# A change to a kernel

A Trainium2 kernel in raw Bass. Each change is traced through the code before it is run; then its result is given, and at the end why.

## The inputs

From the reference program:

~~~python
D_MODEL = 2048
BATCH = 1
SEQ = 256
DEPTH = 1
CHUNK = 64
Q_BLOCK = 128
ROPE_THETA = 10000.0
EPS = 1e-6
DA_HEADS = 8
DA_HEAD_DIM = 128
DA_V_DIM = 2 * DA_HEAD_DIM
DA_QK_WIDTH = DA_HEADS * 2 * DA_HEAD_DIM
DA_WIDTH = DA_HEADS * DA_V_DIM
RW_HEAD_DIM = 64
RW_HEADS = D_MODEL // RW_HEAD_DIM
RW_WIDTH = RW_HEADS * RW_HEAD_DIM
RW_DECAY_RANK = max(32, int(round(math.sqrt(D_MODEL) * 1.8 / 32)) * 32)
RW_AAA_RANK = max(32, int(round(math.sqrt(D_MODEL) * 1.8 / 32)) * 32)
RW_GATE_RANK = max(32, int(round(0.6 * D_MODEL ** 0.8 / 32)) * 32)
RW_GN_EPS = 1e-5 * RW_HEAD_DIM
RW_TOTAL = 3 * RW_WIDTH + RW_DECAY_RANK + RW_AAA_RANK + RW_GATE_RANK
D_FF = -(-8 * D_MODEL // (3 * 256)) * 256
OFF_DA_Q = 0
OFF_DA_K = OFF_DA_Q + DA_QK_WIDTH
OFF_DA_V = OFF_DA_K + DA_QK_WIDTH
OFF_RW = OFF_DA_V + DA_WIDTH
OFF_GATE = OFF_RW + RW_TOTAL
N_IN = OFF_GATE + 2 * D_MODEL
HEAD_DIM = 64
S5_CH = D_MODEL // 4
S5_GROUP = 16
S5_NG = S5_CH // S5_GROUP
S5_P = 64
NSA_KV = 4
def setup_inputs(seed=0):
    out = dict(first_inputs(seed))
    for name, value in second_inputs(seed + 1).items():
        if name != "x":
            out[name + "_2"] = value
    return out
def setup_inputs(seed=0):
    import zlib
    import numpy as np
    out = dict(_drawn_inputs(seed))
    spreads = {}
    factors = {'b_gate': 8.0,
     'rw_w_up': 4.356,
     'rw_k_k': 8.106,
     'rw_ln_b': 8.0,
     's5_lambda_re_2': 64.0,
     's5_lambda_im_2': 64.0,
     's5_log_dt_2': 64.0,
     's5_b_re_2': 64.0,
     's5_b_im_2': 64.0,
     's5_c_re_2': 64.0,
     's5_c_im_2': 64.0,
     's5_b_glu_2': 64.0,
     'nsa_cmp_pos_2': 35.389,
     'rel_bias_2': 6.234,
     'ffn_conv_b_2': 34.545,
     'ln_g_2': 8.275,
     'ln_b_2': 8.452}
    for name, (base, spread) in spreads.items():
        noise = np.random.default_rng([zlib.crc32(name.encode()), seed]).standard_normal(out[name].shape)
        drawn = base * np.exp(spread * noise) if base else spread * noise
        out[name] = __import__('jax').numpy.asarray(drawn.astype(out[name].dtype))
    for name, factor in factors.items():
        out[name] = (out[name] * factor).astype(out[name].dtype)
    return out
~~~

## The kernel

This version passes the check below. Parts that the changes do not touch are left out, as marked.

~~~python
import math
from contextlib import ExitStack
import numpy as np
import concourse.bass as bass
from concourse import mybir
F32 = mybir.dt.float32
ALU = mybir.AluOpType
ACT = mybir.ActivationFunctionType
AX = mybir.AxisListType
P = 128
D = 2048
T = 256
DB = D // P
D_FF = 5632
FB = D_FF // P
DA_HEADS = 8
# ... lines 17 to 19 left out
RW_HEADS = 32
RW_TILES = RW_HEADS // 2
C = 64
# ... lines 23 to 31 left out
RING = 4
SLOT = 16 * 256
# ... lines 34 to 47 left out
        self.name, self.units, self.slots, self.blocks, self.layout = name, units, slots, blocks, layout
        self.slot, self.bank, self.store = slot, bank, store
def plan():
    slot = bank = store = 0
    out = {}
    for name, units, slots, blocks, layout in STAGES:
# ... lines 54 to 58 left out
PLAN, N_SLOTS, N_STORED = plan()
# ... lines 60 to 100 left out
    half = 64
# ... lines 102 to 122 left out
NSA_CONST_W = _at
# ... lines 124 to 142 left out
def build(nc, t_in, t_out):
    ctx = ExitStack()
    with ctx:
        def sb(name, shape):
            return ctx.enter_context(nc.sbuf_tensor(name, shape, F32))
# ... lines 148 to 150 left out
        def sem(name):
            if name not in sems:
                sems[name] = ctx.enter_context(nc.semaphore(name))
            return sems[name]
        ring = sb("weight_ring", [P, RING, SLOT])
        xT = sb("xT", [P, DB, T])
        hT = sb("hT", [P, DB, T])
        yT = sb("yT", [P, DB, T])
        ostage = sb("out_stage", [P, RING, 512])
# ... lines 160 to 163 left out
        psg = [ctx.enter_context(nc.psum_tensor(f"product_bank{i}", [P, 512], F32)) for i in range(4)]
# ... lines 165 to 174 left out
        def carve(*widths, at=0):
            out = []
            for w in widths:
                out.append(arena[:, at:at + w])
                at += w
            assert at <= ARENA, at
            return out
        units = scratch("units", [N_STORED, P, 512])
# ... lines 183 to 188 left out
        w_ready = [sem(f"weight_slot{s}_ready") for s in range(RING)]
        w_used = sem("weight_slots_used")
        bank_free = [sem(f"product_bank{s}_free") for s in range(4)]
        stored = [sem(f"out_stage{s}_stored") for s in range(RING)]
        def stream_weights(sp):
            for s in range(RING):
                sp.dma_start(ring[:, s, :], weights[s, :, :]).then_inc(w_ready[s], 16)
            turns = N_SLOTS // RING
            with sp.Fori(1, turns) as i:
                for s in range(RING):
                    g = sp.snap(i * RING + s)
                    used = sp.snap(i * RING + (s - RING + 1))
                    sp.wait_ge(w_used, used)
                    sp.dma_start(ring[:, s, :], weights[bass.ds(g, 1), :, :].rearrange("o p n -> p (o n)"))\
                        .then_inc(w_ready[s], 16)
# ... lines 204 to 209 stand in the diff
                if st.units % 4 or st.units // 4 - first < 2 or st.slots < 1:
                    for u in range(st.units):
# ... lines 212 to 219 left out
        def wait(eng, s, value):
            if not isinstance(value, int) or value > 0:
                eng.wait_ge(s, value)
        def products(pe, name, src, ready=None, count=1):
            st = PLAN[name]
            if ready:
                pe.wait_ge(sem(ready), count)
            per_slot = max(1, int(1 / st.slots))
            slots = int(max(1, st.slots))
            def unit(i, j):
                b = (st.bank + j) % 4
                bank = psg[b]
                wait(pe, bank_free[b], i + (st.bank + j) // 4)
                for n in range(slots):
                    q = st.slot + (j // per_slot) * slots + n
                    s = q % RING
                    if j % per_slot == 0:
                        pe.wait_ge(w_ready[s], 16 * slots * i + 16 * (q // RING + 1))
                    cols = 256 * per_slot
                    w = ring[:, s, 0:st.blocks * cols].rearrange("p (k n) -> p k n", n=cols)
                    w = w[:, :, (j % per_slot) * 256:(j % per_slot) * 256 + 256]
                    for half in range(2):
                        for k in range(st.blocks):
                            kk = n * st.blocks + k
                            if st.layout == "T":
                                lhs, rhs = w[:, k, half * P:half * P + P], src[:, kk, :]
                            else:
                                lhs, rhs = src[:, kk, half * P:half * P + P], w[:, k, :]
                            out = bank[:, half * T:half * T + T]
                            first = kk == 0 and (slots == 1 or half == 0)
                            mm = pe.matmul(out, lhs, rhs, start=first, stop=kk == slots * st.blocks - 1,
                                           skip_group_check=slots > 1)
# ... lines 252 to 257 stand in the diff
        def store_units(act, name):
            st = PLAN[name]
            def unit(i, j):
                b, o = (st.bank + j) % 4, (st.store + j) % RING
                unit_done(act, st, i, j)
                wait(act, stored[o], 16 * i + 16 * ((st.store + j) // RING))
                act.activation(ostage[:, o, :], psg[b][:, :], ACT.Copy).then_inc(bank_free[b], 1)
                act.wait_ge(bank_free[b], i + (st.bank + j) // 4 + 1)
                row = i * 4 + (st.store + j)
# ... lines 267 to 272 stand in the diff
            for o in range(RING):
                wait(eng, stored[o], 16 * ((end - o + RING - 1) // RING))
# ... lines 275 to 292 left out
        def rms_act(act, tag, src, ready=None):
# ... lines 294 to 305 left out
        def rms_dve(dve, tag, src, gain, dst, add_to=None, done=None):
# ... lines 307 to 351 left out
        def into_y(act, name):
            st = PLAN[name]
            def unit(i, j):
                b = (st.bank + j) % 4
                unit_done(act, st, i, j)
                act.activation(yT[:, 2 * j:2 * j + 2, :], psg[b][:, :].rearrange("p (h t) -> p h t", h=2),
                               ACT.Copy).then_inc(bank_free[b], 1)
# ... lines 359 to 362 left out
        (rw["wl"], rw["al"], rw["gl"], rw["pack"], rw["p"], rw["x"], rw["sg"], rw["a"], rw["g"], rw["kk"],
         rw["sq"], rw["nrm"], rw["cum"], rw["cumex"], rw["Pex"], rw["Pin"], rw["Pinv"], rw["kka"], rw["Bt"],
         rw["kp"], rw["Kt"], rw["AR"], rw["rk"], rw["bonus"], rw["rows"], rw["GB"], rw["GK"], rw["d"]) = carve(
            256, 256, 512, 2 * RW_PW, 2 * 3 * 257, 768, 256, 256, 256, 256,
            256, 256, 256, 256, 256, 256, 256, 256, 256,
            256, 256, 512, 256, 256, 768, 512, 512, 256, at=4096)
# ... lines 369 to 374 stand in the diff
        def rw1_pool(pool):
# ... lines 376 to 378 left out
            pool.dma_start(arena[:, 4096:4096 + 512], units[lo, :, :]).then_inc(sem("lora_loaded"), 16)
            pool.dma_start(rw["gl"], units[lo + 1, :, :]).then_inc(sem("lora_loaded"), 16)
            for b in range(RW_TILES):
                s = b % 2
                if b >= 2:
                    pool.wait_ge(sem("rw1_tile_done"), b - 1)
# ... lines 385 to 394 left out
        def rw1_dve(dve):
# ... lines 396 to 398 left out
            for n, (buf, mu) in enumerate([(rw["wl"], "mu_wl"), (rw["al"], "mu_al"),
# ... lines 400 to 405 left out
                last = dve.scalar_tensor_tensor(buf, rw["d"], misc(mu), buf, ALU.mult, ALU.add)
            last.then_inc(sem("lora_mixed"), 1)
            dve.wait_ge(sem("rw_prev_zero"), 1)
            dve.wait_ge(sem("lora_ready"), 1)
            def tile(i, s):
# ... lines 411 to 417 stand in the diff
                    dve.tensor_tensor(t, rwx[:, s, c, 0:256], rwx[:, s, c, 1:257], ALU.subtract)
                dve.drain()
                for c, (x, mu) in enumerate([(xr, "mu_r"), (xk, "mu_k"), (xv, "mu_v")]):
                    t = [rw["d"], rw["kka"], rw["kp"]][c]
# ... lines 422 to 427 stand in the diff
                dve.drain()
# ... lines 429 to 434 left out
                dve.wait_ge(sem("rw1_norm"), b1)
# ... lines 436 to 442 left out
                dve.wait_ge(sem("rw1_powers"), b1)
# ... lines 444 to 447 left out
                dve.tensor_tensor(ar[:, :, 1, :], v3(xr), v3(rw["Pin"]), ALU.mult)
# ... lines 449 to 454 stand in the diff
                m = const("gram_mask").unsqueeze(1).to_broadcast([P, 2, 128])
                for head in range(2):
                    for kind, dst in enumerate([rw["GB"], rw["GK"]]):
                        two = lambda v: v.rearrange("p (u n) -> p u n", u=2)
# ... lines 459 to 469 stand in the diff
            act.activation(rw["gl"], rw["gl"], ACT.Sigmoid).then_inc(sem("lora_ready"), 1)
            def keep_tile(i, s):
                b1 = 2 * i + s + 1
                act.wait_ge(sem("rw1_tile_done"), b1)
                act.wait_ge(sem("rw1_rows"), b1)
                row = 2 * i + s
                dst = keep[row, :, :] if isinstance(i, int) else keep[bass.ds(row, 1), :, :].rearrange("o p n -> p (o n)")
                for name, src in [("AR", rw["AR"]), ("rows", rw["rows"]), ("GK", rw["GK"]),
                                  ("bonus", rw["bonus"]), ("g", rw["g"]), ("PC", PC_out)]:
                    a, z = KEEP_AT[name]
                    act.dma_start(dst[:, a:z], src).then_inc(sem("rw1_keeps"), 16)
                a, z = KEEP_AT["GBR"]
                gb = rw["GB"].rearrange("p (u w t) -> p u w t", u=4, w=2)
                act.dma_start(dst[:, a:z].rearrange("p (u t) -> p u t", u=4), gb[:, :, 1, :]).then_inc(sem("rw1_keeps"), 16)
                for par in range(2):
                    base = 8 * row if isinstance(i, int) else 8 * row
                    src = gb[64 * par:64 * par + 64, :, 0, :]
                    lu = l_units.rearrange("(b u par) (s t) -> b par s u t", u=4, par=2, s=C)
# ... lines 488 to 497 stand in the diff
                act.wait_ge(sem("rw1_lora_g"), b1)
# ... lines 499 to 521 stand in the diff
                b1 = 2 * i + s + 1
                pe.wait_ge(sem(f"rw1_in{s}"), 64 * i + 64)
                if not (isinstance(i, int) and i == 0 and s == 0):
                    pe.wait_ge(sem("rw1_rows"), b1 - 1)
                    pe.wait_ge(sem("rw1_tile_done"), b1 - 1)
                    pe.wait_ge(sem("rw1_bonus"), b1 - 1)
                pe.matmul(pm[3][:, 0:256], rwp[0:LORA, s, 0:P], rw["wl"][0:LORA, :], start=True, stop=True)
                pe.matmul(pm[3][:, 256:512], rwp[0:LORA, s, P:2 * P], rw["al"][0:LORA, :], start=True, stop=True)\
                    .then_inc(sem("rw1_lora_w"), 1)
# ... lines 531 to 536 stand in the diff
                pe.wait_ge(sem("rw1_norm"), b1)
# ... lines 538 to 543 stand in the diff
                        n = 2 * q + half
                        if n == 4:
                            pe.wait_ge(sem("rw1_bonus"), b1)
                        out = pm[3][:, n * P:n * P + P] if n < 4 else pm[0][:, (n - 4) * P:(n - 4) * P + P]
                        mm = pe.transpose(out, src[:, half * P:half * P + P], const("identity"))
                mm.then_inc(sem("rw1_turned"), 1)
                for kind, src in enumerate([rw["Bt"], rw["Kt"]]):
                    for c in range(NCH):
                        for head in range(2):
                            j = slice(64 * head, 64 * head + 64)
                            u = 2 * kind + c // 2
                            mm = pe.matmul(pm[1 + head][64 * (c % 2):64 * (c % 2) + 64, u * 128:u * 128 + 128],
# ... lines 556 to 572 stand in the diff
            dve.drain()
            dve.memset(inv_M[:, 0:C * C:C + 1], 1.0)
            dve.wait_ge(sem("inv_in"), 16)
            dve.drain()
            for t in range(1, C):
                tmp = inv_tmp[:, 0:t * t].rearrange("p (c s) -> p c s", c=t)
                dve.tensor_tensor(tmp, M[:, 0:t, 0:t],
                                  L[:, 0:t, t:t + 1].rearrange("p s o -> p o s").to_broadcast([P, t, t]), ALU.mult)
# ... lines 581 to 586 stand in the diff
            act.dma_start(m_units, inv_M).then_inc(sem("inv_stored"), 16)
        GT = 4
# ... lines 589 to 592 left out
        obT = yT
        def kept(name, g):
            a, z = KEEP_AT[name]
# ... lines 596 to 601 stand in the diff
                for g in range(GT):
                    b = GT * n + g
# ... lines 604 to 610 left out
        def rw2_pe(pe):
            def group(n):
                pe.wait_ge(sem("rw2_in"), rw2_steps(n))
                for c in range(NCH):
# ... lines 615 to 621 left out
                    def by_rows(terms):
                        seen = set()
                        for rows in (0, 1):
                            if rows:
                                pe.drain()
                            for r, quadrant, out, lhs, rhs in terms:
                                if r == rows:
                                    last = pe.matmul(out, lhs, rhs, start=quadrant not in seen, stop=True,
# ... lines 630 to 633 left out
                    for g, head in heads:
                        h, j, u = 2 * g + head, slice(64 * head, 64 * head + 64), 2 * head + c // 2
                        out = pm[0][tb, h * 64:h * 64 + 64]
# ... lines 637 to 648 stand in the diff
                        out = pm[3][j, g * 64:g * 64 + 64]
                        pe.matmul(out, row(0, g, head), r2_U[tb, h * 64:h * 64 + 64], start=True, stop=False)
                        mm = pe.matmul(out, row(1, g, head), row(2, g, head), start=False, stop=True)
                    mm.then_inc(sem("rw2_S_sum"), 1)
# ... lines 653 to 655 left out
                    for g, head in heads:
                        h, j, u = 2 * g + head, slice(64 * head, 64 * head + 64), 2 * head + c // 2
                        out = pm[2][j, g * 64:g * 64 + 64]
                        terms.append((head, head, out, r2_S[j, g * 64:g * 64 + 64],
                                      kept("AR", g)[j, c * 128 + 64:c * 128 + 128]))
# ... lines 661 to 675 stand in the diff
                    k = NCH * n + c
# ... lines 677 to 698 stand in the diff
                if n:
# ... lines 700 to 713 left out
                for pair in range(GT // 2):
# ... lines 715 to 725 left out
                    for h in range(2):
# ... lines 727 to 732 left out
                        dve.tensor_tensor(d, d, kept("bonus", g), ALU.add)
# ... lines 734 to 745 stand in the diff
        LAM = small[:, 20:22]
        def da_pool(pool):
            stage_stored(pool, "v")
            for h in range(DA_HEADS):
                s = h % 2
# ... lines 751 to 761 stand in the diff
                h1 = 2 * i + s + 1
                pe.wait_ge(sem(f"da_in{s}"), 48 * i + 48)
# ... lines 764 to 779 stand in the diff
                    pe.matmul(pm[3][:, e * T:e * T + T], v[:, 0, e * P:e * P + P], da_pt[:, 0:256], start=True, stop=False)
# ... lines 781 to 795 stand in the diff
# ... lines 796 to 799 left out
            def head(i, s):
# ... lines 801 to 810 left out
# ... lines 811 to 816 stand in the diff
# ... lines 817 to 832 left out
                for qb, (a, z) in enumerate([(0, 256), (256, 384)]):
# ... lines 834 to 839 stand in the diff
                for e in range(2):
                    o = oaT[:, 2 * h + e, :] if isinstance(h, int) else \
                        arena[:, bass.ds(h * 512 + e * 256, 256)]
# ... lines 843 to 856 stand in the diff
                    for m in range(2):
                        n = 2 * qb + m
# ... lines 859 to 909 stand in the diff
            st = PLAN["ffn_in"]
            def unit(i, j):
# ... lines 912 to 916 left out
                act.activation(silu[:, j % 4, :], psg[b][:, 0:T], ACT.Silu).then_inc(sem("ffn_silu"), 1)
# ... lines 918 to 980 left out
        def s5_dve(dve):
# ... lines 982 to 1058 left out
            for i in range(ST):
# ... lines 1060 to 1081 left out
                S = s5_t[:, 3072 + 512 * (i % 2):3072 + 512 * (i % 2) + 512]
# ... lines 1083 to 1100 left out
        def s5_pe(pe):
# ... lines 1102 to 1110 left out
            for i in range(ST):
# ... lines 1112 to 1117 left out
                S = s5_t[:, 3072 + 512 * (i % 2):3072 + 512 * (i % 2) + 512]
# ... lines 1119 to 1164 left out
                pe.wait_ge(sem("attn_head_done"), SB_AT + h + 1)
# ... lines 1166 to 1177 left out
                act.activation(hT[r, 4 + b, :], pm[2][r, 0:256], ACT.Copy).then_inc(sem("attn_head_done"), 1)
# ... lines 1179 to 1193 left out
        NH, NG, NCMP = 16, 4, 15
        (n_q, n_kd, n_v, n_kcs, n_bias, n_BC, n_g, n_oc) = carve(2048, 2048, 1024, 2 * 1028, 768, 480, 96, NSA_CONST_W)
        at = 2048 + 2048 + 1024 + 2056 + 768 + 480 + 96 + NSA_CONST_W
# ... lines 1197 to 1210 left out
            pool.wait_ge(sem("attn_head_done"), SB_AT + SB_HEADS)
# ... lines 1212 to 1234 left out
                    pool.wait_ge(sem("attn_head_done"), NSA_AT_HEAD + h - 1)
# ... lines 1236 to 1298 left out
                pe.wait_ge(sem("attn_head_done"), NSA_AT_HEAD + h + 1)
# ... lines 1300 to 1332 left out
                act.activation(hT[r, 8 + b, :], pm[0][r, 0:256], ACT.Copy).then_inc(sem("attn_head_done"), 1)
# ... lines 1334 to 1409 left out
                pe.wait_ge(sem("attn_head_done"), XA_AT + h + 1)
# ... lines 1411 to 1421 left out
                act.activation(xoT[:, h, :], pm[2][:, 0:T], ACT.Copy).then_inc(sem("attn_head_done"), 1)
# ... lines 1423 to 1461 left out
        def conv_dve(dve):
# ... lines 1463 to 1466 left out
            def unit(i, j):
# ... lines 1468 to 1472 left out
                U, V = cvu[:, j % 4, :, :], cvt[:, j % 2, :, :]
# ... lines 1474 to 1479 left out
                for h in range(2):
                    last = dve.scalar_tensor_tensor(V[:, h, :], U[:, h, 0:256], col(h, 0), V[:, h, :], ALU.mult, ALU.add)
                dve.drain().then_inc(sem("conv_done"), 1)
                dve.nop().then_inc(sem("conv_read"), 1)
# ... lines 1484 to 1489 left out
            with dve.Fori(1, st.units // 4) as i:
                for j in range(4):
# ... lines 1492 to 1497 stand in the diff
        @block.gpsimd
        def _(pool):
# ... lines 1500 to 1507 stand in the diff
            sb_pool(pool)
# ... lines 1509 to 1515 left out
        def _(pe):
            pe.wait_ge(sem("consts_loaded"), 16)
# ... lines 1518 to 1531 stand in the diff
            products(pe, "ffn_in", hT, ready="ffn_in")
            products(pe, "ffn_out", fT, ready="ffn_ready")
# ... lines 1534 to 1553 left out
        def _(act):
# ... lines 1555 to 1566 stand in the diff
            rms_act(act, "ffn_pre", xT[:, :, :], ready="x_mixed")
# ... lines 1568 to 1585 left out
# ... lines 1586 to 1595 stand in the diff
            ffn_dve(dve)
            rms_dve(dve, "ffn_post", yT[:, :, :], "g_ffn_post", yT[:, :, :], add_to=xT[:, :, :], done="block1_done")
# ... lines 1598 to 1605 left out
def slots_of(w, blocks, cols=256):
    rows, n = w.shape
    parts = rows // (P * blocks)
# ... lines 1609 to 1620 left out
    parts = {n: slots_of(w[:, a:b], 16) for n, (a, b) in cols.items()}
# ... lines 1622 to 1667 left out
    lora, gate_cols = w_in[:, 12288:12736], w_in[:, 12736:16832]
    lora = np.concatenate([padded(lora[:, 0:96], P), padded(lora[:, 96:192], P), lora[:, 192:448]], 1)
    interleave = lambda w: np.stack([w[:, :D_FF].reshape(D, FB, P), w[:, D_FF:].reshape(D, FB, P)], 2).reshape(D, 2 * D_FF)
    parts = {
        "rkv": slots_of(rwkv, 16), "lora": slots_of(lora, 16),
        "qk": slots_of(np.concatenate([da_q, da_k], 1), 16), "v": slots_of(da_v, 16),
        "gates": slots_of(gate_cols, 16), "branch_a": slots_of(i["w_branch_a"][0], 16),
        "branch_b": slots_of(i["w_branch_b"][0], 16), "out": slots_of(i["w_out"][0], 16),
        "ffn_in": slots_of(interleave(i["w_ffn_in"][0]), 16), "ffn_out": slots_of(i["w_ffn_out"][0], 11),
# ... lines 1677 to 1731 left out
~~~

## The check

Each version is built for the chip and then run in the instruction-level simulator with its race detector on. The run must end, and the outputs must be finite and agree with the reference within bounds. A version can fail by a data race, a semaphore race, a deadlock, NaN or inf, wrong values, a read of memory that it has not written, or a refusal by the build. The simulator fills memory that was never written with NaN and refuses most reads of bytes that still belong to an earlier tile.

## Change 1, to the kernel above

~~~diff
--- before.py
+++ after.py
@@ -204,6 +204,17 @@
             for g in range(turns * RING, N_SLOTS):
                 sp.wait_ge(w_used, g - RING + 1)
                 sp.dma_start(ring[:, g % RING, :], weights[g, :, :]).then_inc(w_ready[g % RING], 16)
+        def run(steps):
+            for _ in steps:
+                pass
+        def weave(products_, mixer, every):
+            for n, _ in enumerate(mixer):
+                for _ in range(every(n) if callable(every) else every):
+                    next(products_, None)
+            run(products_)
+        def chain(*parts):
+            for part in parts:
+                yield from part
         def groups(eng, st):
             def over(body):
                 first = 1 if (st.bank < 4 or st.slot < RING) else 0
@@ -252,6 +263,26 @@
                     if j % per_slot == per_slot - 1:
                         mm.then_inc(w_used, 1)
             groups(pe, st)(unit)
+        def quarters(pe, name, src, ready=None, count=1):
+            st = PLAN[name]
+            if ready:
+                pe.wait_ge(sem(ready), count)
+            for u in range(st.units):
+                b, s = (st.bank + u) % 4, (st.slot + u) % RING
+                wait(pe, bank_free[b], (st.bank + u) // 4)
+                pe.wait_ge(w_ready[s], 16 * ((st.slot + u) // RING + 1))
+                w = ring[:, s, :].rearrange("p (k n) -> p k n", n=256)
+                for half in range(2):
+                    for k in range(16):
+                        if st.layout == "T":
+                            lhs, rhs = w[:, k, half * P:half * P + P], src[:, k, :]
+                        else:
+                            lhs, rhs = src[:, k, half * P:half * P + P], w[:, k, :]
+                        mm = pe.matmul(psg[b][:, half * T:half * T + T], lhs, rhs, start=k == 0, stop=k == 15)
+                        if k == 7 or (k == 15 and half == 0):
+                            yield
+                mm.then_inc(w_used, 1)
+                yield
         def unit_done(eng, st, i, j):
             slots, per_slot = int(max(1, st.slots)), max(1, int(1 / st.slots))
             eng.wait_ge(w_used, i * 4 * slots + st.slot + (j // per_slot + 1) * slots)
@@ -267,6 +298,19 @@
                 act.dma_start(units[bass.ds(row, 1), :, :].rearrange("o p n -> p (o n)") if not isinstance(row, int)
                               else units[row, :, :], ostage[:, o, :]).then_inc(stored[o], 16)
             groups(act, st)(unit)
+        def store_quarters(act, name):
+            st = PLAN[name]
+            for u in range(st.units):
+                yield
+                yield
+                yield
+                b, o = (st.bank + u) % 4, (st.store + u) % RING
+                unit_done(act, st, 0, u)
+                wait(act, stored[o], 16 * ((st.store + u) // RING))
+                act.activation(ostage[:, o, :], psg[b][:, :], ACT.Copy).then_inc(bank_free[b], 1)
+                act.wait_ge(bank_free[b], (st.bank + u) // 4 + 1)
+                act.dma_start(units[st.store + u, :, :], ostage[:, o, :]).then_inc(stored[o], 16)
+                yield
         def stage_stored(eng, name):
             st = PLAN[name]
             end = st.store + st.units
@@ -369,6 +413,7 @@
         rwp = rw["pack"].rearrange("p (s n) -> p s n", s=2)
         rwx = rw["p"].rearrange("p (s c n) -> p s c n", s=2, c=3)
         PC_out = small[:, 8:12]
+        KEPT = 16 * 9
         def rwkv_unit(u):
             st = PLAN["rkv"]
             return units[st.store + u, :, :]
@@ -411,7 +456,7 @@
                 b1 = 2 * i + s + 1
                 dve.wait_ge(sem(f"rw1_in{s}"), 64 * i + 64)
                 if not (isinstance(i, int) and i == 0 and s == 0):
-                    dve.wait_ge(sem("rw1_kept"), b1 - 1)
+                    dve.wait_ge(sem("rw1_keeps"), KEPT * (b1 - 1))
                 dx = rw["GB"]
                 for c, (x, mu) in enumerate([(xr, "mu_r"), (xk, "mu_k"), (xv, "mu_v")]):
                     t = [rw["d"], rw["kka"], rw["kp"]][c]
@@ -422,6 +467,7 @@
                     last = dve.scalar_tensor_tensor(x, t, pcol(s, mu), rwx[:, s, c, 1:257], ALU.mult, ALU.add)
                 dve.drain()
                 dve.tensor_scalar(rw["kk"], xk, pcol(s, "k_k"), None, ALU.mult).then_inc(sem("rw1_kk_raw"), 1)
+                yield
                 dve.wait_ge(sem("rw1_sigmoids"), b1)
                 dve.tensor_scalar(rw["sg"], rw["sg"], -math.exp(-0.5), None, ALU.mult)
                 dve.tensor_scalar(rw["kp"], rw["a"], -1.0, pcol(s, "k_a"), ALU.add, ALU.mult)
@@ -449,6 +495,7 @@
                 dve.tensor_tensor(rw["Bt"], rw["kka"], rw["Pinv"], ALU.mult)
                 dve.tensor_tensor(rw["Kt"], rw["kp"], rw["Pinv"], ALU.mult)
                 dve.tensor_copy(PC_out, rw["Pin"][:, C - 1:T:C]).then_inc(sem("rw1_operands"), 1)
+                yield
                 dve.wait_ge(sem("rw1_bonus_sum"), b1)
                 dve.tensor_tensor(rw["bonus"], pm[0][:, 256:512], xv, ALU.mult).then_inc(sem("rw1_bonus"), 1)
                 dve.wait_ge(sem("rw1_grams"), b1)
@@ -459,11 +506,9 @@
                         last = dve.tensor_tensor(two(dst[:, 256 * head:256 * head + 256]),
                                                  two(pm[1 + head][:, 256 * kind:256 * kind + 256]), m, ALU.mult)
                 last.then_inc(sem("rw1_tile_done"), 1)
-            tile(0, 0)
-            tile(0, 1)
-            with dve.Fori(1, RW_TILES // 2) as i:
-                tile(i, 0)
-                tile(i, 1)
+                yield
+            for b in range(RW_TILES):
+                yield from tile(b // 2, b % 2)
         def rw1_act(act):
             act.wait_ge(sem("lora_mixed"), 1)
             act.activation(rw["wl"], rw["wl"], ACT.Tanh)
@@ -488,10 +533,10 @@
                     d = lu[row, par, :, :, :] if isinstance(i, int) else \
                         lu[bass.ds(row, 1), par, :, :, :].rearrange("o s u t -> s (o u) t")
                     act.dma_start(d, src).then_inc(sem("rw1_keeps"), 16)
-                act.wait_ge(sem("rw1_keeps"), 16 * 9 * b1)
-                act.nop().then_inc(sem("rw1_kept"), 1)
             def tile(i, s):
                 b1 = 2 * i + s + 1
+                if b1 > 1:
+                    act.wait_ge(sem("rw1_keeps"), KEPT * (b1 - 1))
                 act.wait_ge(sem("rw1_lora_w"), b1)
                 act.activation(rw["sg"], pm[3][:, 0:256], ACT.Sigmoid, bias=pcol(s, "w0"))
                 act.activation(rw["a"], pm[3][:, 256:512], ACT.Sigmoid, bias=pcol(s, "a0"))
@@ -499,23 +544,23 @@
                 act.activation(rw["g"], pm[1][:, 0:256], ACT.Copy).then_inc(sem("rw1_sigmoids"), 1)
                 act.wait_ge(sem("rw1_kk_raw"), b1)
                 act.activation(rw["sq"], rw["kk"], ACT.Square).then_inc(sem("rw1_kk_sq"), 1)
+                yield
                 act.wait_ge(sem("rw1_kk_sum"), b1)
                 act.activation(rw["nrm"], pm[0][:, 0:256], ACT.Sqrt).then_inc(sem("rw1_norm"), 1)
                 act.wait_ge(sem("rw1_cum"), b1)
                 act.activation(rw["Pex"], rw["cumex"], ACT.Exp)
                 act.activation(rw["Pin"], rw["cum"], ACT.Exp)
                 act.activation(rw["Pinv"], rw["cum"], ACT.Exp, scale=-1.0).then_inc(sem("rw1_powers"), 1)
+                yield
                 act.wait_ge(sem("rw1_turned"), b1)
                 r = rw["rows"].rearrange("p (q n) -> p q n", q=6)
                 act.activation(r[:, 0:4, :], pm[3][:, 0:512].rearrange("p (q n) -> p q n", q=4), ACT.Copy)
                 act.activation(r[:, 4:6, :], pm[0][:, 0:256].rearrange("p (q n) -> p q n", q=2), ACT.Copy)\
                     .then_inc(sem("rw1_rows"), 1)
                 keep_tile(i, s)
-            tile(0, 0)
-            tile(0, 1)
-            with act.Fori(1, RW_TILES // 2) as i:
-                tile(i, 0)
-                tile(i, 1)
+                yield
+            for b in range(RW_TILES):
+                yield from tile(b // 2, b % 2)
         def rw1_pe(pe):
             pe.wait_ge(sem("lora_ready"), 1)
             def tile(i, s):
@@ -531,6 +576,7 @@
                 pe.matmul(pm[1][:, 0:256], rwp[:, s, 2 * P:3 * P], rw["gl"][:, 0:256], start=True, stop=False)
                 pe.matmul(pm[1][:, 0:256], rwp[:, s, 3 * P:4 * P], rw["gl"][:, 256:512], start=False, stop=True)\
                     .then_inc(sem("rw1_lora_g"), 1)
+                yield
                 pe.wait_ge(sem("rw1_kk_sq"), b1)
                 pe.matmul(pm[0][:, 0:256], const("head_ones"), rw["sq"], start=True, stop=True)\
                     .then_inc(sem("rw1_kk_sum"), 1)
@@ -538,6 +584,7 @@
                 pe.wait_ge(sem("rw1_cum"), b1)
                 pe.matmul(pm[0][:, 256:512], const("head_ones"), rw["rk"], start=True, stop=True)\
                     .then_inc(sem("rw1_bonus_sum"), 1)
+                yield
                 pe.wait_ge(sem("rw1_operands"), b1)
                 for q, src in enumerate([rw["Bt"], rw["Kt"], xv]):
                     for half in range(2):
@@ -556,17 +603,16 @@
                                            src[j, c * C:c * C + C], rw["AR"][j, c * 128:c * 128 + 128],
                                            start=True, stop=True)
                 mm.then_inc(sem("rw1_grams"), 1)
-            tile(0, 0)
-            tile(0, 1)
-            with pe.Fori(1, RW_TILES // 2) as i:
-                tile(i, 0)
-                tile(i, 1)
-        inv_L, inv_M, inv_tmp = carve(C * C, C * C, C * C, at=4096)
+                yield
+            for b in range(RW_TILES):
+                yield from tile(b // 2, b % 2)
+        inv_L, inv_M = carve(C * C, C * C, at=4096)
+        inv_tmp = yT[:, :, :].rearrange("p b t -> p (b t)")
         def inv_pool(pool):
-            pool.wait_ge(sem("rw1_kept"), RW_TILES)
+            pool.wait_ge(sem("rw1_keeps"), KEPT * RW_TILES)
             pool.dma_start(inv_L, l_units).then_inc(sem("inv_in"), 16)
         def inv_dve(dve):
-            dve.wait_ge(sem("rw1_kept"), RW_TILES)
+            dve.wait_ge(sem("rw1_keeps"), KEPT * RW_TILES)
             L = inv_L.rearrange("p (s t) -> p s t", s=C)
             M = inv_M.rearrange("p (c t) -> p c t", c=C)
             dve.memset(inv_M, 0.0)
@@ -581,6 +627,7 @@
                 dve.drain()
                 last = dve.reduce_sum(M[:, 0:t, t:t + 1], tmp, AX.X)
                 dve.drain()
+                yield
             dve.nop().then_inc(sem("inv_done"), 1)
         def inv_act(act):
             act.wait_ge(sem("inv_done"), 1)
@@ -596,6 +643,7 @@
             return r2k[:, g, a:z]
         def rw2_pool(pool):
             pool.wait_ge(sem("inv_stored"), 16)
+            pool.wait_ge(sem("attn_head_done"), DA_HEADS)
             for n in range(RW_TILES // GT):
                 if n:
                     pool.wait_ge(sem("rw2_group_done"), n)
@@ -637,12 +685,14 @@
                         terms.append((head, par, out, kept("AR", g)[j, c * 128:c * 128 + 64], r2_S[j, g * 64:g * 64 + 64]))
                         terms.append((par, par, out, kept("GK", g)[tb, u * 128:u * 128 + 64], row(2, g, head)))
                     by_rows(terms).then_inc(sem("rw2_X_sum"), 1)
+                    yield
                     pe.wait_ge(sem("rw2_X"), k + 1)
                     for g, head in heads:
                         h, u = 2 * g + head, 2 * head + c // 2
                         mm = pe.matmul(pm[1][tb, h * 64:h * 64 + 64], r2m[tb, g, u, :],
                                        r2_X[tb, h * 64:h * 64 + 64], start=True, stop=True)
                     mm.then_inc(sem("rw2_U_sum"), 1)
+                    yield
                     pe.wait_ge(sem("rw2_U"), k + 1)
                     for g, head in heads:
                         h, j = 2 * g + head, slice(64 * head, 64 * head + 64)
@@ -661,15 +711,18 @@
                         terms.append((par, head, out, r2_U[tb, h * 64:h * 64 + 64], kept("GBR", g)[tb, u * 64:u * 64 + 64]))
                         terms.append((par, head, out, row(2, g, head), kept("GK", g)[tb, u * 128 + 64:u * 128 + 128]))
                     by_rows(terms).then_inc(sem("rw2_Y_sum"), 1)
+                    yield
                 for pair in range(GT // 2):
                     q = (GT // 2) * n + pair
                     pe.wait_ge(sem("rw2_Y"), NCH * (n + 1))
                     pe.matmul(pm[0][:, :], const("head_mean"), r2_Y[:, pair * 512:pair * 512 + 512], start=True, stop=True)\
                         .then_inc(sem("rw2_mean"), 1)
+                    yield
                     pe.wait_ge(sem("rw2_sq"), q + 1)
                     pe.matmul(pm[1][:, :], const("head_mean"), r2_sq, start=True, stop=True).then_inc(sem("rw2_var"), 1)
+                    yield
             for n in range(RW_TILES // GT):
-                group(n)
+                yield from group(n)
         def rw2_act(act):
             def group(n):
                 for c in range(NCH):
@@ -677,22 +730,27 @@
                     tb = slice(64 * (c % 2), 64 * (c % 2) + 64)
                     act.wait_ge(sem("rw2_X_sum"), k + 1)
                     act.activation(r2_X[tb, :], pm[0][tb, :], ACT.Copy).then_inc(sem("rw2_X"), 1)
+                    yield
                     act.wait_ge(sem("rw2_U_sum"), k + 1)
                     act.activation(r2_U[tb, :], pm[1][tb, :], ACT.Copy).then_inc(sem("rw2_U"), 1)
+                    yield
                     act.wait_ge(sem("rw2_Y_sum"), k + 1)
                     if n and c == 0:
                         act.wait_ge(sem("rw2_group_done"), n)
                     act.activation(r2_Y.rearrange("p (g t) -> p g t", g=GT)[:, :, c * C:c * C + C],
                                    pm[2][:, 0:256].rearrange("p (g t) -> p g t", g=GT), ACT.Copy)\
                         .then_inc(sem("rw2_Y"), 1)
+                    yield
                 for pair in range(GT // 2):
                     q = (GT // 2) * n + pair
                     act.wait_ge(sem("rw2_centred"), q + 1)
                     act.activation(r2_sq, r2_d, ACT.Square).then_inc(sem("rw2_sq"), 1)
+                    yield
                     act.wait_ge(sem("rw2_var"), q + 1)
                     act.activation(r2_sq, pm[1][:, :], ACT.Sqrt, bias=small[:, 2:3]).then_inc(sem("rw2_root"), 1)
+                    yield
             for n in range(RW_TILES // GT):
-                group(n)
+                yield from group(n)
         def rw2_dve(dve):
             def group(n):
                 dve.wait_ge(sem("rw2_in"), rw2_steps(n))
@@ -734,12 +792,13 @@
                         dve.drain()
                         last = dve.tensor_tensor(obT[:, b, :], d, kept("g", g), ALU.mult)
                 last.then_inc(sem("rw2_group_done"), 1)
+                yield
             for n in range(RW_TILES // GT):
-                group(n)
+                yield from group(n)
         SB_AT, NSA_AT_HEAD, XA_AT = DA_HEADS, DA_HEADS + 8, DA_HEADS + 8 + 16
         NSA_SOFT_AT, XA_SOFT_AT = DA_HEADS, DA_HEADS + 16
         oaT = arena[:, 0:4096].rearrange("p (b t) -> p b t", b=DB)
-        DA_AT = 4096
+        DA_AT = 12288
         (da_in, da_q, da_k, da_t, da_s, da_p, da_pt, da_sq, da_r, da_st) = carve(
             2 * 1536, 512, 512, 512, 768, 384, 384, 512, 256, 16, at=DA_AT)
         dain = da_in.rearrange("p (s c n) -> p s c n", s=2, c=3)
@@ -751,11 +810,13 @@
                 if h >= 2:
                     pool.wait_ge(sem("attn_head_done"), h - 1)
                 elif h == 0:
-                    pool.wait_ge(sem("rw2_group_done"), RW_TILES // GT)
+                    pool.wait_ge(sem("rw1_keeps"), KEPT * RW_TILES)
                 for c, row in enumerate([PLAN["qk"].store + h, PLAN["qk"].store + 8 + h, PLAN["v"].store + h]):
                     pool.dma_start(dain[:, s, c, :], units[row, :, :]).then_inc(sem(f"da_in{s}"), 16)
         def da_pe(pe):
             pe.wait_ge(sem("lam_in"), 1)
+            pe.wait_ge(sem("rw1_rows"), RW_TILES)
+            pe.wait_ge(sem("rw1_tile_done"), RW_TILES)
             pe.matmul(pm[0][:, 0:2], const("ones"), da_st[:, 0:2], start=True, stop=True).then_inc(sem("lam_sum"), 1)
             pe.wait_ge(sem("lam_done"), 1)
             def head(i, s):
@@ -764,16 +825,19 @@
                 pe.matmul(pm[0][:, :], const("rotate"), dain[:, s, 0, :], start=True, stop=True)
                 pe.matmul(pm[1][:, :], const("rotate"), dain[:, s, 1, :], start=True, stop=True)\
                     .then_inc(sem("da_rotated"), 1)
+                yield
                 pe.wait_ge(sem("da_roped"), h1)
                 for m in range(2):
                     q, k = da_q[:, m * T:m * T + T], da_k[:, m * T:m * T + T]
                     pe.matmul(pm[m][:, 0:256], q[:, P:T], k, start=True, stop=True)
                     mm = pe.matmul(pm[m][:, 256:384], q[:, 0:P], k[:, 0:P], start=True, stop=True)
                 mm.then_inc(sem("attn_scores"), 1)
+                yield
                 pe.wait_ge(sem("attn_probs"), h1)
                 pe.transpose(pm[2][:, 0:128], da_p[:, 256:384], const("identity"))
                 pe.transpose(pm[2][:, 128:256], da_p[:, 0:128], const("identity"))
                 pe.transpose(pm[2][:, 256:384], da_p[:, 128:256], const("identity")).then_inc(sem("attn_turned"), 1)
+                yield
                 pe.wait_ge(sem("attn_pt"), h1)
                 for e in range(2):
                     v = dain[:, s, 2, :].rearrange("p (h e) -> p h e", h=2)
@@ -781,15 +845,17 @@
                     mm = pe.matmul(pm[3][:, e * T + P:e * T + T], v[:, 1, e * P:e * P + P], da_pt[:, 256:384],
                                    start=False, stop=True)
                 mm.then_inc(sem("attn_out"), 1)
+                yield
                 pe.wait_ge(sem("da_sq"), h1)
                 pe.matmul(pm[2][:, 0:256], const("ones"), da_sq[:, 0:256], start=True, stop=False)
                 pe.matmul(pm[2][:, 0:256], const("ones"), da_sq[:, 256:512], start=False, stop=True)\
                     .then_inc(sem("da_sq_sum"), 1)
+                yield
                 pe.wait_ge(sem("attn_head_done"), h1)
-            with pe.Fori(0, DA_HEADS // 2) as i:
-                head(i, 0)
-                head(i, 1)
+            for h in range(DA_HEADS):
+                yield from head(h // 2, h % 2)
         def da_dve(dve):
+            dve.wait_ge(sem("rw1_keeps"), KEPT * RW_TILES)
             dve.tensor_tensor(da_st[:, 0:2], misc("lam_q"), misc("lam_k"), ALU.mult).then_inc(sem("lam_in"), 1)
             dve.wait_ge(sem("lam_exp"), 1)
             dve.tensor_tensor(LAM[:, 0:1], da_st[:, 3:4], da_st[:, 2:3], ALU.subtract)
@@ -811,6 +877,7 @@
                 dve.drain()
                 dve.tensor_tensor(da_q, da_q, da_t, ALU.add)
                 dve.tensor_tensor(da_k, da_k, da_sq, ALU.add).then_inc(sem("da_roped"), 1)
+                yield
                 dve.wait_ge(sem("attn_scores"), h1)
                 S = da_s.rearrange("p (m n) -> p m n", m=2)
                 for m in range(2):
@@ -834,6 +901,9 @@
                     last = dve.scalar_tensor_tensor(da_p[:, a:z], S[:, 1, a:z], da_st[:, 12 + qb:13 + qb], da_t[:, a:z],
                                                     ALU.mult, ALU.add)
                 last.then_inc(sem("attn_probs"), 1)
+                yield
+                yield
+                yield
                 dve.wait_ge(sem("da_root"), h1)
                 dve.reciprocal(da_r, da_r)
                 dve.drain()
@@ -843,14 +913,15 @@
                     last = dve.scalar_tensor_tensor(o, pm[3][:, e * T:e * T + T], da_st[:, 14 + e:15 + e], da_r,
                                                     ALU.mult, ALU.mult)
                 last.then_inc(sem("attn_head_done"), 1)
-            with dve.Fori(0, DA_HEADS // 2) as i:
-                head(i, 0)
-                head(i, 1)
+                yield
+            for h in range(DA_HEADS):
+                yield from head(h // 2, h % 2)
         def da_act(act):
             act.wait_ge(sem("lam_sum"), 1)
             act.activation(da_st[:, 2:4], pm[0][:, 0:2], ACT.Exp).then_inc(sem("lam_exp"), 1)
             def head(i, s):
                 h1 = 2 * i + s + 1
+                yield
                 act.wait_ge(sem("attn_max"), h1)
                 S = da_s.rearrange("p (m n) -> p m n", m=2)
                 for qb, (a, z) in enumerate([(0, 256), (256, 384)]):
@@ -859,51 +930,67 @@
                         act.activation(S[:, m, a:z], S[:, m, a:z], ACT.Exp, scale=float(P) ** -0.5,
                                        bias=da_st[:, 4 + n:5 + n], accum_out=da_st[:, 8 + n:9 + n])
                 act.drain().then_inc(sem("attn_exp"), 1)
+                yield
                 act.wait_ge(sem("attn_turned"), h1)
                 act.activation(da_pt, pm[2][:, 0:384], ACT.Copy).then_inc(sem("attn_pt"), 1)
+                yield
                 act.wait_ge(sem("attn_out"), h1)
                 act.activation(da_sq, pm[3][:, :], ACT.Square).then_inc(sem("da_sq"), 1)
+                yield
                 act.wait_ge(sem("da_sq_sum"), h1)
                 act.activation(da_r, pm[2][:, 0:256], ACT.Sqrt, scale=1.0 / 256, bias=small[:, 1:2])\
                     .then_inc(sem("da_root"), 1)
-            with act.Fori(0, DA_HEADS // 2) as i:
-                head(i, 0)
-                head(i, 1)
+                yield
+            for h in range(DA_HEADS):
+                yield from head(h // 2, h % 2)
         gates = arena[:, 4096:4096 + 8192].rearrange("p (b t) -> p b t", b=32)
-        mixT = hT
+        mixT = hT[:, :, :]
         def gates_pool(pool):
             stage_stored(pool, "gates")
-            pool.wait_ge(sem("attn_head_done"), DA_HEADS)
+            pool.wait_ge(sem("rw2_group_done"), RW_TILES // GT)
             st = PLAN["gates"]
             for n in range(16):
                 pool.dma_start(gates[:, 2 * n:2 * n + 2, :].rearrange("p b t -> p (b t)"), units[st.store + n, :, :])\
-                    .then_inc(sem("gates_in"), 16)
+                    .then_inc(sem(f"gates_in{n // 8}"), 16)
+        def branch_a_act(act):
+            st = PLAN["branch_a"]
+            act.wait_ge(w_used, PLAN["gates"].slot + 16)
+            for u in range(8):
+                yield
+                yield
+                yield
+                b = (st.bank + u) % 4
+                unit_done(act, st, 0, u)
+                act.activation(mixT[:, 2 * u:2 * u + 2, :], psg[b][:, :].rearrange("p (h t) -> p h t", h=2), ACT.Copy)\
+                    .then_inc(bank_free[b], 1)
+                yield
+            act.drain().then_inc(sem("branch_a_ready"), 1)
         def gates_dve(dve):
-            dve.wait_ge(sem("gates_in"), 256)
             b = params[:, 16 * NORMS.index("b_gate_a"):16 * NORMS.index("b_gate_a") + 32]
-            dve.tensor_tensor(gates, gates, b.unsqueeze(2).to_broadcast([P, 32, T]), ALU.add)\
-                .then_inc(sem("gates_biased"), 1)
+            for w in range(2):
+                g = gates[:, 16 * w:16 * w + 16, :]
+                dve.wait_ge(sem(f"gates_in{w}"), 128)
+                dve.tensor_tensor(g, g, b[:, 16 * w:16 * w + 16].unsqueeze(2).to_broadcast([P, 16, T]), ALU.add)\
+                    .then_inc(sem("gates_biased"), 1)
             dve.wait_ge(sem("gates_open"), 1)
-            dve.wait_ge(w_used, PLAN["gates"].slot + 16)
-            for name in ("branch_a", "branch_b"):
-                st = PLAN[name]
-                for u in range(8):
-                    b = (st.bank + u) % 4
-                    unit_done(dve, st, 0, u)
-                    mix = mixT[:, 2 * u:2 * u + 2, :]
-                    ps = psg[b][:, :].rearrange("p (h t) -> p h t", h=2)
-                    if name == "branch_a":
-                        last = dve.tensor_tensor(mix, ps, gates[:, 2 * u:2 * u + 2, :], ALU.mult)
-                        last.then_inc(bank_free[b], 1)
-                    else:
-                        g = gates[:, 16 + 2 * u:16 + 2 * u + 2, :]
-                        dve.tensor_tensor(g, ps, g, ALU.mult).then_inc(bank_free[b], 1)
-                        dve.drain()
-                        last = dve.tensor_tensor(mix, mix, g, ALU.add)
+            dve.wait_ge(sem("branch_a_ready"), 1)
+            dve.tensor_tensor(mixT, mixT, gates[:, 0:16, :], ALU.mult)
+            dve.wait_ge(sem("gates_open"), 2)
+            st = PLAN["branch_b"]
+            for u in range(8):
+                b = (st.bank + u) % 4
+                unit_done(dve, st, 0, u)
+                mix = mixT[:, 2 * u:2 * u + 2, :]
+                g = gates[:, 16 + 2 * u:16 + 2 * u + 2, :]
+                dve.tensor_tensor(g, psg[b][:, :].rearrange("p (h t) -> p h t", h=2), g, ALU.mult).then_inc(bank_free[b], 1)
+                dve.drain()
+                dve.tensor_tensor(mix, mix, g, ALU.add)
             dve.drain().then_inc(sem("mix_ready"), 1)
         def gates_act(act):
-            act.wait_ge(sem("gates_biased"), 1)
-            act.activation(gates, gates, ACT.Sigmoid).then_inc(sem("gates_open"), 1)
+            for w in range(2):
+                g = gates[:, 16 * w:16 * w + 16, :]
+                act.wait_ge(sem("gates_biased"), w + 1)
+                act.activation(g, g, ACT.Sigmoid).then_inc(sem("gates_open"), 1)
         fT = arena[:, 0:FB * T].rearrange("p (b t) -> p b t", b=FB)
         silu = carve(4 * T, at=16384)[0].rearrange("p (s t) -> p s t", s=4)
         def ffn_act(act):
@@ -1492,6 +1579,13 @@
                     unit(i, j)
             dve.drain().then_inc(sem("conv_ready"), 1)
         block = ctx.enter_context(nc.Block())
+        def beside_da(n):
+            return 1 + (n % 5 in (1, 3, 4))
+        def beside_rw2(n):
+            return n % 2
+        def inverse_steps(n):
+            share = lambda m: round((C - 1) * (m / (5 * DA_HEADS)) ** (1 / 3))
+            return share(n + 1) - share(n)
         @block.sync
         def _(sp):
             stream_weights(sp)
@@ -1500,8 +1594,8 @@
             load_inputs(pool)
             rw1_pool(pool)
             inv_pool(pool)
+            da_pool(pool)
             rw2_pool(pool)
-            da_pool(pool)
             gates_pool(pool)
             mem_pool(pool)
             s5_pool(pool)
@@ -1518,14 +1612,10 @@
             rms_pe(pe, "mix_pre")
             products(pe, "rkv", hT, ready="mix_in")
             products(pe, "lora", hT)
-            products(pe, "qk", hT)
-            products(pe, "v", hT)
-            products(pe, "gates", hT)
-            rw1_pe(pe)
-            rw2_pe(pe)
-            da_pe(pe)
-            products(pe, "branch_a", oaT, ready="gates_open")
-            products(pe, "branch_b", obT)
+            weave(chain(quarters(pe, "qk", hT), quarters(pe, "v", hT)), rw1_pe(pe), 2)
+            weave(quarters(pe, "gates", hT), da_pe(pe), beside_da)
+            weave(quarters(pe, "branch_a", oaT, ready="attn_head_done", count=DA_HEADS), rw2_pe(pe), beside_rw2)
+            products(pe, "branch_b", obT, ready="rw2_group_done", count=RW_TILES // GT)
             products(pe, "out", mixT, ready="mix_ready")
             rms_pe(pe, "mix_post")
             rms_pe(pe, "ffn_pre")
@@ -1555,12 +1645,12 @@
             act.wait_ge(sem("small_set"), 1)
             act.wait_ge(sem("x_loaded"), 16)
             rms_act(act, "mix_pre", xT[:, :, :])
-            for name in ("rkv", "lora", "qk", "v", "gates"):
-                store_units(act, name)
-            rw1_act(act)
+            store_units(act, "rkv")
+            store_units(act, "lora")
+            weave(chain(store_quarters(act, "qk"), store_quarters(act, "v")), rw1_act(act), 2)
+            weave(store_quarters(act, "gates"), da_act(act), beside_da)
             inv_act(act)
-            rw2_act(act)
-            da_act(act)
+            weave(branch_a_act(act), rw2_act(act), beside_rw2)
             gates_act(act)
             into_y(act, "out")
             rms_act(act, "mix_post", yT[:, :, :])
@@ -1586,10 +1676,9 @@
         def _(dve):
             dve.wait_ge(sem("params_loaded"), 16)
             rms_dve(dve, "mix_pre", xT[:, :, :], "g_mix_pre", hT[:, :, :], done="mix_in")
-            rw1_dve(dve)
-            inv_dve(dve)
-            rw2_dve(dve)
-            da_dve(dve)
+            run(rw1_dve(dve))
+            weave(inv_dve(dve), da_dve(dve), inverse_steps)
+            run(rw2_dve(dve))
             gates_dve(dve)
             rms_dve(dve, "mix_post", yT[:, :, :], "g_mix_post", yT[:, :, :], add_to=xT[:, :, :], done="x_mixed")
             rms_dve(dve, "ffn_pre", xT[:, :, :], "g_ffn_pre", hT[:, :, :], done="ffn_in")
~~~

### Trace

1. Hunks in order.
 - `run`, `weave`, `chain`: build-time interleavers.
 - `quarters`: products in psg banks, four yields a unit. `store_quarters`: the ACT side, using `ostage`, `stored`, `bank_free`.
 - `KEPT` = 144. `rw1_kept` goes, and its waits move to `rw1_keeps`.
 - rw1 dve/act/pe become unrolled generators.
 - `inv_tmp` moves from the arena to yT. inv_dve yields.
 - rw2 becomes generators, and rw2_pool adds `attn_head_done` 8.
 - `DA_AT` goes 4096 -> 12288, with new gates in da_pool, da_pe and da_dve.
 - gates: two halves, `gates_in0/1`, new `branch_a_act`, new `branch_a_ready`.
 - Engine programs: DA runs before rw2, woven with products, stores and the inverse.

2. Quarter counts. `quarters` yields at half 0 k=7, half 0 k=15, half 1 k=7, and after `mm.then_inc(w_used, 1)`: four. `store_quarters` yields three times empty, then its body runs in the fourth step. The ACT wait for unit u therefore sits in the same numbered step as the PE increment. `qk` has 4096/256 = 16 units and `v` has 8, so 96 quarters. rw1_pe and rw1_act each yield 3 times per tile, 48 steps times 2 = 96. The counts agree.

3. Can the rw1 weave deadlock? PE order is m0 p0 m1 p1; ACT order is a0 s0 a1 s1. a0 needs `rw1_lora_w` and `rw1_lora_g` (m0) and `rw1_kk_raw` (DVE). s0 needs at most p0. m1 waits `rw1_kk_sq` (a0) and `rw1_norm` (a1). a1 needs `rw1_kk_sum`, which m1 issues before that wait, and s0, which needs only p0. m2 needs DVE operands, which need a1's powers; a2 needs m2's `rw1_turned`. m3 needs `rw1_rows` 1 from a2. A product of unit u needs `bank_free` from unit u-4, an earlier s step. Tile 15 has the same shape. No cycle.

4. Are kept tiles overwritten early once the in-tile wait is gone? keep_tile issues 6 + 1 + 2 = 9 DMAs, 144 counts. The next ACT tile begins `act.wait_ge(sem("rw1_keeps"), KEPT * (b1 - 1))`, before it writes `g` or `rows` and before the next nine DMAs. DVE waits the same value before touching `GB`, AR, bonus or PC_out. Only one batch is in flight, so a multiple of 144 can be met only by full landings, as the Trainium skill's DMA page asks (only full counts mean landed). For b1=2 the wait is 144; at the end inv and DA wait 2304. Closed for the printed lines; pool lines 385 to 394 are left out.

5. rw1 to DA memory. DA widths add to 6928, ending at 12288+6928 = 19216. rw1 runs well past 12288, so DA overlaps it. da_pool and da_dve both wait for 2304 keeps, and keep_tile waits `rw1_tile_done` and `rw1_rows`, so every rw1 reader is finished. ACT's first DA write follows `lam_sum`, which follows `lam_in`. ARENA's value is left out: whether 19216 fits is not visible. Growth in the peak cannot be formed. The old inverse needed 16384.

6. PSUM from rw1 to DA. pm[0] and pm[3] were last read by ACT (`rw1_rows`); pm[1] and pm[2] by DVE (`rw1_tile_done`). da_pe waits 16 on both before its first matmul. Products use only psg, which are different banks, so the skill's PSUM bank collision rule is not touched. A `start` on half 1 clears bits for half 0 of the bank, but half 0 is complete and nothing adds to it later.

7. DA weave. da_pe yields 5 per head; da_act yields 5 per head, the first empty. `beside_da` gives 1,2,1,2,2 = 8 per head, 64 in total = 16 gates units times 4. PE m0 needs `lam_done`, which needs a0's `lam_exp`, which needs m0's earlier `lam_sum`: no cycle. m2 waits `attn_probs` (after a1), m3 `attn_pt` (a2), m4 `da_sq` (a3), and m5 starts with `attn_head_done` 1, which needs a4's root. Each a(k) sits behind s(k-1), which needs only p(k-1). Closed.

8. Inverse inside DA on DVE. da_dve yields 5 times 8 = 40. share(1) = round(63*0.292) = 18, share(40) = 63, and inv_dve yields 63 times (t=1..63). `run(products_)` then issues the nop directly after the last `dve.drain()`. `inv_in` comes from inv_pool, ahead of da_pool on the pool queue, so it never waits on DA. inv_L and inv_M take 4096..12288, ending exactly where DA starts. `inv_tmp` needs 63*63 = 3969 of yT's 4096. Each yield follows a drain, so a DA instruction slipped between steps removes no hazard guard. Does another engine hold yT then? `obT` is written only by the later rw2_dve, and into_y("out") is later still.

9. rw2 entry. rw2_pool waits `inv_stored` and `attn_head_done` 8. inv_act follows the DA weave on ACT and needs `inv_done`, which DVE issues after its weave: reachable. PE enters pm[0] after its final `attn_head_done` 8 wait, by which time the pm[2] and pm[3] readers are done. Does the r2 carve avoid oaT at 0..4096, now live across rw2? Those lines (589 to 592) are left out; rw1 and the inverse both start at 4096, but this remains unseen.

10. rw2 weave. Per group: 4 chunks times 3 yields plus 2 pairs times 2 = 16 on PE and on ACT, 64 in total. `n % 2` gives 32 quarters = 8 branch_a units. PE mean/var and ACT square/root are in matching steps: var waits `rw2_sq` from the previous ACT step, root waits var. rw2_dve runs alone and needs no branch work. No cycle.

11. branch_a_act writes hT while `gates` products read hT? `act.wait_ge(w_used, PLAN["gates"].slot + 16)` precedes its first write; the increment is on the last matmul of each slot, and the skill states matmuls complete in program order. oaT is read after `attn_head_done` 8. Each psg read follows unit_done and frees its bank.

12. Gates. Eight DMAs per semaphore give 128, as waited. The load waits `rw2_group_done` 4, so r2 buffers under 4096..12288 are dead. DVE biases each half, ACT opens it on `gates_biased` w+1, and DVE multiplies half 0 after `gates_open` 1 and `branch_a_ready`, then half 1 after `gates_open` 2. The mixT multiply is separated from the first `mix` add by a `dve.drain()`. DVE's bank_free increments come after ACT's, through `branch_a_ready`. branch_b waits `rw2_group_done` 4 before reading obT, so the removed `gates_open` gate is not missed. mixT as an AP slices as before.

13. Stage waits. da_pool's `stage_stored(pool, "v")` is met by stores inside ACT's rw1 weave, which need nothing from da_pool. rw1_pool's own stage wait is left out; loading `lora` needs only rkv and lora, stored before the weave.

14. Weighing. No printed line yields a cycle, an unordered pair or a short count. Unseen risks are ARENA against 19216, the r2 offset, and any leftover `rw1_kept` wait. The riskiest new access is DA's buffers at 12288 over live rw1 tiles, closed by `pool.wait_ge(sem("rw1_keeps"), KEPT * RW_TILES)` and its DVE twin. The forecast is that the version passes.

Verdict before the run: it passes the check (chance of passing: 83 in 100).

### Result

The version passed the check.

## Why change 1 passed

A near version failed with a data race:

~~~text
PsumBankConflict: PSUM bank conflict (core 0): PE WRITE(mixer_bank0) and the earlier Activation READ(mixer_bank0) both use PSUM bank 4, partitions 0-31, and nothing orders them: the earlier instruction is Activation instruction #397 and engine PE is only synchronized with Activation instructions through #395.
Prior Instruction I-8429 : ACT Activation out=[dt.float32@arena_set+13850:[[19328, 128], [1, 256]]] in=[dt.float32@mixer_bank0_set:[[512, 128], [1, 256]], 0, 1, 0] func=ActivationFunctionType.Copy  update:S[rw1_rows]++1
[cut]
~~~

From that version to this one:

~~~diff
--- before.py
+++ after.py
@@ -816,4 +816,6 @@
         def da_pe(pe):
             pe.wait_ge(sem("lam_in"), 1)
+            pe.wait_ge(sem("rw1_rows"), RW_TILES)
+            pe.wait_ge(sem("rw1_tile_done"), RW_TILES)
             pe.matmul(pm[0][:, 0:2], const("ones"), da_st[:, 0:2], start=True, stop=True).then_inc(sem("lam_sum"), 1)
             pe.wait_ge(sem("lam_done"), 1)
@@ -854,4 +856,5 @@
                 yield from head(h // 2, h % 2)
         def da_dve(dve):
+            dve.wait_ge(sem("rw1_keeps"), KEPT * RW_TILES)
             dve.tensor_tensor(da_st[:, 0:2], misc("lam_q"), misc("lam_k"), ALU.mult).then_inc(sem("lam_in"), 1)
             dve.wait_ge(sem("lam_exp"), 1)
~~~

The easiest place to break was the move of DA ahead of rw2. In the old order, `rw2_pe` stood between rw1 and DA and waited `rw2_in`. That traced back through `inv_stored` and `rw1_kept` to ACT's last tile. With DA woven straight after rw1, `lam_in` alone proves only that DVE has moved on, not that ACT has read pm[0].

The near version shows this. PE's write to `mixer_bank0` met ACT's unordered Copy, I-8429, which updates `rw1_rows`. PE was synchronized with ACT only through #395, and the read was #397. The PE write is likely the `pm[0][:, 0:2]` matmul of `ones`.

This version adds `pe.wait_ge(sem("rw1_rows"), RW_TILES)`, which orders that pair. It also adds the `rw1_tile_done` wait for DVE's reads of pm[1] and pm[2]. DVE's wait for `KEPT * RW_TILES` before `lam_in` covers ACT a second time, because keep_tile issues its DMAs after `rw1_rows`. Which wait alone would suffice was not run.

The deciding rule is in the message and in the Trainium skill's PSUM page: two engines on one bank and quadrant must be ordered, whichever columns they touch.

On a chip. No chip run of this version is shown, and a pass in the simulator leaves that open.

The trace in hindsight. The forecast was right. Step 6 decided it: it named `rw1_rows` for pm[0] and pm[3] and `rw1_tile_done` for pm[1] and pm[2], the waits the near version lacked. The recounts hold: 96 quarters, 9 DMAs and 144 counts a tile, 2304 in all, 8 quarters per DA head, 63 inverse steps.

Step 5's space doubt is settled: the message shows an arena row of 19328, above 19216. It also puts `rows` at 13338, so rw1 ends at 15386 and does overlap DA. Step 9's r2 offset, step 12's r2 extent, and the unseen pool lines in steps 4 and 13 rested on left-out code; the pass clears them only for the simulator.

To carry over. When a phase is moved up to follow a different one, list every engine's last read of each PSUM bank the new phase writes first, and find a wait on the writing engine that covers each reader; a semaphore from one engine need not prove that another has finished.
